# A change to a kernel

A Trainium2 kernel in Tile. Each change is traced through the code before it is run; then its result is given, and at the end why.

## The inputs

From the reference program:

~~~python
D_MODEL = 1024
BATCH = 1
SEQ = 256
DEPTH = 4
N_MIXERS = 3
N_GDN = (DEPTH + 2) // 3
N_SB = (DEPTH + 1) // 3
N_DSA = DEPTH // 3
D_FF = 2816
NORM_EPS = 1e-6
ROPE_THETA = 500000.0
Q_BLOCK = 128
GDN_HEADS = 8
GDN_HEAD_DIM = 128
GDN_DIM = GDN_HEADS * GDN_HEAD_DIM
GDN_CONV = 4
GDN_CHUNK = 64
GDN_IN = 4 * GDN_DIM + 2 * GDN_HEADS
SB_HEADS = 8
SB_HEAD_DIM = 128
SB_DIM = SB_HEADS * SB_HEAD_DIM
DSA_HEADS = 8
DSA_Q_RANK = 384
DSA_KV_RANK = 256
DSA_ROPE_DIM = 32
DSA_NOPE_DIM = 96
DSA_QK_DIM = DSA_ROPE_DIM + DSA_NOPE_DIM
DSA_V_DIM = 128
DSA_IDX_HEADS = 8
DSA_IDX_DIM = 64
DSA_TOPK_MAX = 256
DSA_IN = DSA_Q_RANK + DSA_KV_RANK + DSA_ROPE_DIM + DSA_IDX_DIM + DSA_IDX_HEADS
DEPTH_2 = 2
GLA_HEADS = 4
GLA_DK = 128
GLA_DV = 128
GLA_QK = GLA_HEADS * GLA_DK
GLA_V = GLA_HEADS * GLA_DV
GLA_GATE_RANK = 16
GLA_GATE_NORM = 16.0
GLA_CHUNK = 64
GMLP_GROUPS = 4
GMLP_GROUP_CH = 128
GMLP_WIDTH = GMLP_GROUPS * GMLP_GROUP_CH
GMLP_CHUNK = 128
MOBA_HEADS = 4
MOBA_HD = 128
def setup_inputs(seed=0):
    out = dict(first_inputs(seed))
    for name, value in second_inputs(seed + 1).items():
        if name != "x":
            out[name + "_2"] = value
    return out
def setup_inputs(seed=0):
    import zlib
    import numpy as np
    out = dict(_drawn_inputs(seed))
    spreads = {}
    factors = {'dsa_cq_norm': 3.186,
     'dsa_ckv_norm': 8.0,
     'dsa_kidx_norm': 3.281,
     'b_gate_2': 7.629,
     'gla_norm_w_2': 26.928,
     'gmlp_ln_g_2': 52.31,
     'gmlp_ln_b_2': 50.008,
     'gmlp_b_s_2': 2.996}
    for name, (base, spread) in spreads.items():
        noise = np.random.default_rng([zlib.crc32(name.encode()), seed]).standard_normal(out[name].shape)
        drawn = base * np.exp(spread * noise) if base else spread * noise
        out[name] = jnp.asarray(drawn.astype(out[name].dtype))
    for name, factor in factors.items():
        out[name] = (out[name] * factor).astype(out[name].dtype)
    return out
~~~

## The kernel

This version passes the check below. Parts that the changes do not touch are left out, as marked.

~~~python
from collections import deque
from contextlib import ExitStack, contextmanager
import numpy as np
import concourse.bacc as bacc
import concourse.bass as bass
import concourse.tile as tile
from concourse import mybir
from concourse.bass_utils import run_bass_kernel_spmd
from concourse.masks import make_identity
F32 = mybir.dt.float32
F32R = mybir.dt.float32r
I32 = mybir.dt.int32
AF = mybir.ActivationFunctionType
ALU = mybir.AluOpType
PSUM = bass.MemoryType.PSUM
P = 128
S = 256
D = 1024
NK = D // P
DFF = 2816
NCH = DFF // 256
EPS = 1e-6
SLOTS = 57
ST = 3
WB = 6
LN_EPS = 1e-5
ALPHA = 4**0.25
def pack(a):
    k, n = a.shape
    return a.reshape(k // P, P, n).transpose(1, 0, 2).reshape(P, -1)
def cols(v):
    return v.reshape(-1, P).T
class Params:
    def __init__(self):
        self.parts, self.at, self.n = [], {}, 0
    def add(self, name, a):
        assert a.shape[0] == P and a.ndim == 2
        self.parts.append(a)
        self.at[name] = (self.n, a.shape[1])
        self.n += a.shape[1]
def ffn_blocks(wgu, wdn):
    out = []
    for c in range(NCH):
        s = slice(c * 256, c * 256 + 256)
        u = slice(DFF + c * 256, DFF + c * 256 + 256)
        g = np.concatenate([wgu[:, s], wgu[:, u]], axis=1)
        out += [pack(g[:512]), pack(g[512:])]
        if c:
            out.append(pack(wdn[c * 256 - 256 : c * 256]))
    return out + [pack(wdn[DFF - 256 :])]
def rows(v):
    return np.broadcast_to(v.reshape(1, -1), (P, v.size))
def padded(w):
    return np.concatenate([w, np.zeros((w.shape[0], P - w.shape[1]), w.dtype)], axis=1)
def gdn_blocks(w, wo):
    z = lambda c: [pack(w[:512, c : c + 512]), pack(w[512:, c : c + 512])]
    out = z(3072) + [pack(padded(w[:, 4096:]))]
    for c in (1024, 1536, 2048, 0, 2560, 512, 3584):
        out += z(c)
    return out + [pack(wo[k * 256 : k * 256 + 256]) for k in range(4)]
def sb_blocks(w, wo):
    out = []
    for g in range(2):
        for t in (2, 0, 1):
            c = t * 1024 + g * 512
            out += [pack(w[:512, c : c + 512]), pack(w[512:, c : c + 512])]
    return out + [pack(wo[k * 256 : k * 256 + 256]) for k in range(4)]
def dsa_blocks(w, wuq, wqi, wuk, wuv, wo):
    v = np.concatenate([w[:, :384], w[:, 640:]], axis=1)
    out = [pack(v[:512]), pack(v[512:]), pack(w[:, 384:640]), pack(wqi)]
    out += [pack(wuq[:, :512]), pack(wuq[:, 512:]), pack(wuk), pack(wuv)]
    return out + [pack(wo[k * 256 : k * 256 + 256]) for k in range(4)]
def rope_tables(r):
    half = r // 2
    inv = np.float32(500000.0) ** (-np.arange(half, dtype=np.float32) * np.float32(2.0 / r))
    ang = np.arange(S, dtype=np.float32)[:, None] * inv[None, :].astype(np.float32)
    f = lambda z: z.astype(np.float32).reshape(2, P, half).transpose(1, 0, 2).reshape(P, 2 * half)
    return f(np.cos(ang)), f(np.sin(ang))
# ... lines 79 to 94 left out
STAGES = ["a0", "m0", "c0", "a1", "m1", "c1", "a2", "m2", "c2", "a3", "m3", "c3", "final", "s0", "s1"]
# ... lines 96 to 115 left out
def layout(i, stages):
# ... lines 117 to 124 left out
    for st in stages:
        l = int(st[1]) if st[0] in "acm" else 0
        if st[0] == "s":
            l = int(st[1])
# ... lines 129 to 135 left out
        elif st[0] in "ac":
            n = "ffn1" if st[0] == "a" else "ffn2"
            blocks += ffn_blocks(i[n + "_w_gu"][l], i[n + "_w_down"][l])
            gains.add(st, cols(i[n + "_norm"][l]))
        elif st[0] == "m":
# ... lines 141 to 148 left out
            elif l % 3 == 1:
                blocks += sb_blocks(i["sb_w_in"][j], i["sb_w_out"][j])
            else:
                n = ["w_in", "w_uq", "w_qidx", "w_uk", "w_uv", "w_out"]
                blocks += dsa_blocks(*[i["dsa_" + z][j] for z in n])
# ... lines 154 to 158 left out
    def __init__(self, b, n):
        self.n = n
        self.t = [b.t(2, S, dt=F32R) for _ in range(n // 2)] + [b.t(S, dt=F32R).unsqueeze(1) for _ in range(n % 2)]
    def __getitem__(self, i):
        p, k, s = i
        return self.t[k // 2][p, k % 2, s]
class Build:
    def __init__(self, nc, tc, ctx, dram, shapes, prm, gains):
# ... lines 167 to 169 left out
        pool = lambda name, **k: ctx.enter_context(tc.tile_pool(name=name, bufs=1, **k))
# ... lines 171 to 176 left out
        self.ident = self.cp.tile([P, P], F32, name="ident")
        make_identity(nc, self.ident)
        self.prm = self.cp.tile([P, prm.n], F32, name="prm")
        self.gains = self.cp.tile([P, max(gains.n, 1)], F32, name="gains")
        self.ones = self.cp.tile([P, P], F32, name="ones")
        nc.vector.memset(self.ones, 1.0)
        self.fetched, self.later = deque(), None
    def functions(self, name, after=None):
        z = self.nc.scalar.preload_act_table_set(name)
        self.tc.keep_in_program_order(z)
        self.behind(z, after)
        return z
    def exp_ln(self, after=None):
        return self.functions("natural_log_exp_and_others", after)
    @contextmanager
    def rank(self, p):
        now, self.tc.cur_priority = self.tc.cur_priority, p
        yield
        self.tc.cur_priority = now
    def behind(self, a, b):
        if b is not None:
            nosync = mybir.DependencyInfo(mybir.DependencyClass.NoSync, mybir.DependencyReason.DATA)
            self.tc.add_manual_dep(a.ins, b.ins.name, nosync, reason="order")
    def uid(self, s):
        self.n += 1
        return f"{s}_{self.n}"
    def par(self, name):
        o, n = self.prm_at[name]
        return self.prm[:, o : o + n]
    def sb(self, shape, tag, dt=F32, bufs=4):
        return self.ap.tile(shape, dt, tag=tag, name=self.uid(tag), bufs=bufs)
    def bank(self, tag):
        return self.ps.tile([P, 512], F32, tag=tag, name=self.uid(tag), bufs={"acc": 4}.get(tag, 2))
    def t(self, *shape, dt=F32):
        n = int(np.prod(shape))
        i = self.slots.popleft()
        t = self.ap.tile([P, 512], dt, tag=f"s{i}", name=self.uid(f"s{i}"), bufs=1)[:, :n]
        self.owner[t.tensor.name] = i
        if len(shape) == 1:
            return t
        names = "abc"[: len(shape)]
        return t.rearrange(f"p ({' '.join(names)}) -> p {' '.join(names)}", **dict(zip(names[1:], shape[1:])))
    def ts(self, k, *shape, dt=F32):
        return [self.t(*shape, dt=dt) for _ in range(k)]
    def free(self, *tiles):
        for t in tiles:
            if isinstance(t, (list, tuple)):
                self.free(*t)
            elif isinstance(t, Blocks):
                self.free(*t.t)
            else:
                self.slots.append(self.owner.pop(t.tensor.name))
    def fetch(self, n=1, x=lambda i: None):
        i = self.cur + len(self.fetched)
        w = self.widths[i]
        st = self.wp.tile([P, 2048], F32, tag="st", name=self.uid("st"), bufs=ST)
        src = self.d["w"][self.off : self.off + P * w].rearrange("(p w) -> p w", p=P)
        for z in range(n):
            q = slice(z * w // n, (z + 1) * w // n)
            self.nc.sync.dma_start(st[:, q], src[:, q])
            x(z)
        self.off += P * w
        self.fetched.append((st, w))
    def weights(self, a, b):
# ... lines 241 to 243 left out
        st, w = self.fetched.popleft()
        assert w == a * b, (w, a, b, self.cur)
        self.cur += 1
        if self.later and self.cur == 6:
            self.later()
        rows = []
        n = 1024 // b
        fine = self.cur <= 2
        for i in range(0, a, n):
            m = min(n, a - i) * b
            h = self.wp.tile([P, 1024], F32R, tag="wh", name=self.uid("wh"), bufs=WB)
            l = self.wp.tile([P, 1024], F32R, tag="wl", name=self.uid("wl"), bufs=WB)
            for o in range(0, m, 512):
                nc.scalar.copy(h[:, o : min(m, o + 512)], st[:, i * b + o : i * b + min(m, o + 512)])
            hold = self.holds.popleft() if self.holds else None
            e = nc.gpsimd if hold == "gpsimd" else nc.vector
            for o in range(0, m, 512 if fine else m):
                c = slice(o, min(m, o + 512) if fine else m)
                z = e.tensor_tensor(l[:, c], st[:, i * b + c.start : i * b + c.stop], h[:, c].bitcast(F32), ALU.subtract)
                if hold and hold != "gpsimd":
                    self.behind(z, hold)
            rows += [(h[:, z : z + b], l[:, z : z + b]) for z in range(0, m, b)]
        return rows
    def w2(self):
        return self.weights(4, 512) + self.weights(4, 512)
    def mm3(self, out, xh, xl, wh, wl, start, stop):
        mm = self.nc.tensor.matmul
        mm(out, xh, wh, start=start, stop=False)
        mm(out, xh, wl, start=False, stop=False)
        mm(out, xl, wh, start=False, stop=stop)
    def rsqrt(self, v, n):
        V = self.nc.vector
# ... lines 276 to 288 left out
    def rsqrt1(self, v):
        V = self.nc.vector
# ... lines 291 to 303 left out
    def split(self, x, g):
        H, L = Blocks(self, NK), Blocks(self, NK)
        o = self.gains_at[g][0]
        for k in range(NK):
            z, h, gk = x[k // 2][:, k % 2, :], H[:, k, :], self.gains[:, o + k : o + k + 1]
            self.nc.scalar.activation(h, z, AF.Copy, scale=gk)
            self.nc.vector.scalar_tensor_tensor(L[:, k, :], z, gk, h.bitcast(F32), ALU.mult, ALU.subtract)
        return H, L
    def sums(self, x, tag="tr"):
        nc = self.nc
        sq = self.ts(4, 2, S)
        for j in range(4):
            nc.scalar.activation(sq[j], x[j], AF.Square)
            if j:
                nc.gpsimd.tensor_tensor(sq[0], sq[0], sq[j], ALU.add)
        z = sq[0]
        nc.gpsimd.tensor_tensor(z[:, 0, :], z[:, 0, :], z[:, 1, :], ALU.add)
        ps = self.bank(tag)[:, 0:2]
        for t in range(2):
# ... lines 323 to 325 left out
    def norm(self, ps, p, tag="tr"):
        v = self.sb([P, 2], "msq")
        with self.rank(p):
            self.nc.vector.tensor_scalar(v, ps, 1.0 / D, EPS, ALU.mult, ALU.add)
            y = self.rsqrt(v, 2)
            r = [y[:, t : t + 1] for t in range(2)]
        with self.rank(self.mid):
            return r, self.along(r, tag)
    def xT(self, x):
        nc = self.nc
        H, L = Blocks(self, NK), Blocks(self, NK)
        def part(t):
            for c in range(2):
                ps = self.bank("tr")
                for j in range(4):
                    nc.tensor.transpose(ps[:, j * P : j * P + P], x[t][c][:, j * P : j * P + P], self.ident)
                at = lambda z, j: z.t[c * 2 + j][:, :, t * P : t * P + P]
                p = ps.rearrange("p (a b) -> p a b", a=4)
                for j in range(2):
                    nc.scalar.copy(at(H, j), p[:, 2 * j : 2 * j + 2, :])
                for j in range(2):
                    nc.vector.tensor_tensor(at(L, j), p[:, 2 * j : 2 * j + 2, :], at(H, j).bitcast(F32), ALU.subtract)
        self.finish = lambda: part(1)
        with self.rank(self.mark or self.tc.cur_priority):
            part(0)
        return H, L
    def along(self, r, tag="tr"):
        ps = self.bank(tag)[:, :S]
        for t in range(2):
            z = self.sb([P, P], "rr", bufs=2)
            self.nc.vector.tensor_scalar(z, self.ones, r[t], None, ALU.mult)
            self.nc.tensor.transpose(ps[:, t * P : t * P + P], z, self.ident)
        rb = self.t(S)
        self.nc.scalar.copy(rb, ps)
        return rb
    def accumulate(self, acc, pairs, first, last):
# ... lines 362 to 367 left out
        for i, a, t, c in order:
            if last and t and self.mark is None:
                self.mark = self.tc.cur_priority
            (hT, lT), (wh, wl) = pairs[i], ws[i][a]
            q = slice(t * P, t * P + P)
            s = slice(c * 512, c * 512 + 512)
            self.mm3(acc[t][c], hT[:, a, q], lT[:, a, q], wh[:, s], wl[:, s], first and i == 0 and a == 0, last and i == n - 1 and a == 1)
        self.free(*pairs)
    def accumulateT(self, acc, pairs, first, last):
# ... lines 377 to 383 left out
        for n, (i, a, j) in enumerate(order):
            if n == len(order) * 3 // 4:
                self.mid = self.tc.cur_priority
            (h, l), (wh, wl) = (z[:, a, :] for z in pairs[i]), ws[i][a]
            begin, end = first and (i, a) == rows[0], last and (i, a) == rows[-1]
            for f in range(2):
                out = acc[j][:, f * S : f * S + S]
                s = slice((2 * j + f) * P, (2 * j + f + 1) * P)
                mm(out, wh[:, s], h, start=begin and f == 0, stop=False, skip_group_check=True)
                mm(out, wh[:, s], l, start=False, stop=False, skip_group_check=True)
                mm(out, wl[:, s], h, start=False, stop=end, skip_group_check=True)
        self.free(*pairs)
    def accs(self):
        return [[self.bank("acc") for c in range(2)] for t in range(2)]
    def cols512(self, X, banks, first=False):
        XH, XL = X
        w = self.w2()
        order = [(k, t) for t in range(2) for k in range(NK)] if first else [(k, t) for k in range(NK) for t in range(2)]
        for i, (k, t) in enumerate(order):
            if i == len(order) // 2:
                self.mid = self.tc.cur_priority
            if first and i == 3:
                self.finish()
            wh, wl = w[k]
            q = slice(t * P, t * P + P)
            self.mm3(banks[t], XH[:, k, q], XL[:, k, q], wh, wl, k == 0, k == NK - 1)
    def ffn(self, x, st):
        nc = self.nc
        V, A = nc.vector, nc.scalar
        X = self.split(x, st)
# ... lines 414 to 444 left out
    def residual(self, x, pairs):
        acc = [self.bank("acc") for _ in range(4)]
        for j, p in enumerate(pairs):
            self.accumulateT(acc, p() if callable(p) else p, j == 0, j == 1)
        for j in range(4):
            self.nc.vector.tensor_tensor(x[j], acc[j].rearrange("p (a s) -> p a s", a=2), x[j], ALU.add)
        return x
    def feat4(self, X, tag="mm"):
        XH, XL = X
# ... lines 454 to 456 left out
        for k, (wh, wl) in enumerate(w):
            if k == NK // 2:
                self.mid = self.tc.cur_priority
            for f in range(4):
                out = banks[f // 2][:, f % 2 * S : f % 2 * S + S]
                s = slice(f * P, f * P + P)
                mm(out, wh[:, s], XH[:, k, :], start=k == 0 and f % 2 == 0, stop=False, skip_group_check=True)
                mm(out, wh[:, s], XL[:, k, :], start=False, stop=False, skip_group_check=True)
                mm(out, wl[:, s], XH[:, k, :], start=False, stop=k == NK - 1, skip_group_check=True)
        return banks
    def proj_tok(self, XH, XL, ws, out, t):
        for k in range(NK):
            s = slice(t * P, t * P + P)
            self.mm3(out, XH[:, k, s], XL[:, k, s], *ws[k], k == 0, k == NK - 1)
    def proj_feat(self, XH, XL, ws, out, f):
        for k in range(NK):
            wh, wl = ws[k]
            s = slice(f * P, f * P + P)
            mm = self.nc.tensor.matmul
            mm(out, wh[:, s], XH[:, k, :], start=k == 0, stop=False, skip_group_check=True)
            mm(out, wh[:, s], XL[:, k, :], start=False, stop=False, skip_group_check=True)
            mm(out, wl[:, s], XH[:, k, :], start=False, stop=k == NK - 1, skip_group_check=True)
    def feat2(self, X, w, hp, tag="mm"):
        b = self.bank(tag)
        for a in range(2):
            self.proj_feat(*X, w, b[:, a * S : a * S + S], hp * 2 + a)
        if hp == 0:
            self.mid = self.tc.cur_priority
        return b
    def gdn(self, x, st):
        nc, par = self.nc, self.par
        V, A, G_ = nc.vector, nc.scalar, nc.gpsimd
# ... lines 489 to 495 left out
        X = self.split(x, st)
        def zproj():
            banks = [self.bank("mm") for _ in range(2)]
            self.cols512(X, banks)
            return banks
        def silu(banks):
            zs = self.ts(2, 512)
            for t in range(2):
                A.activation(zs[t], banks[t], AF.Silu, scale=r[t])
            return zs
# ... lines 506 to 516 left out
        def qkv(kind, G, banks=None):
            out = []
            w = None if banks else self.w2()
            for hp in range(2):
                cv, c0 = self.ts(2, 2, S)
                b = banks[hp] if banks else self.feat2(X, w, hp)
                V.tensor_tensor(c0, b.rearrange("p (a s) -> p a s", a=2), bc(rb, 2), ALU.mult)
                for a in range(2):
# ... lines 525 to 530 left out
                z = A.activation(cv, cv, AF.Silu)
                self.behind(z, order[0])
                out.append(cv)
            order[0] = z
            return out
        at = lambda z, h, c: z[h // 2][:, h % 2, c * P : c * P + P]
        def tok(z, c):
            ps = self.bank("tr")
            for h in range(4):
                nc.tensor.transpose(hb(ps, h), at(z, h, c), self.ident)
            return ps
        def norms(ps, out):
            sq = self.t(4, P)
            A.activation(sq, hv(ps), AF.Square)
            V.tensor_reduce(out, sq, mybir.AxisListType.X, ALU.add)
            self.free(sq)
        k = [qkv(1, 0, first)]
        baT = self.t(S)
        A.copy(baT[0:16, :], b[0:16, :S])
        b = self.bank("tr")
        for t in range(2):
# ... lines 552 to 561 left out
        A.activation(e2, t2, AF.Abs)
        self.behind(A.activation(e2, e2, AF.Exp, scale=-1.0), z)
        A.activation(sp, e2, AF.Ln, bias=1.0)
        f = lambda z: z.rearrange("p t n -> p (t n)")
        V.scalar_tensor_tensor(f(sp), f(t2), 0.0, f(sp), ALU.max, ALU.add)
        self.behind(A.activation(ea, par(f"{st}_al"), AF.Exp), z)
        gb = self.sb([P, 2, 16], "gb")
        V.tensor_scalar(gb[:, :, 0:8], sp[:, :, 0:8], -1.0, None, ALU.mult)
# ... lines 570 to 578 left out
        E = {}
# ... lines 580 to 590 left out
        def solve(G):
# ... lines 592 to 596 left out
            for c in range(2):
                ps = tok(k[G], c)
                kt[G, c] = self.t(4, P)
                A.copy(kt[G, c], hv(ps))
                norms(ps, nv[:, c, :])
            V.tensor_scalar(nv, nv, EPS, None, ALU.add)
# ... lines 603 to 611 left out
            for c in range(2):
# ... lines 613 to 616 left out
                qk[G, c] = self.t(4, P)
                A.copy(qk[G, c], hv(ps))
                b1 = self.bank("tr")
                for h in range(4):
# ... lines 621 to 633 left out
            while s < 64:
# ... lines 635 to 644 left out
                if s < 32:
                    V.transpose(T, pu)
                    A.copy(Uc, pu)
                    nm.rotate()
                s *= 2
            for c in range(2):
                for z in halves:
                    A.copy(U[G, c][z, :, z], pu[z, 4 * c : 4 * c + 4])
            pt, ps, pu = b8(), b8(), b8()
            for c, h, i in tiles:
                nc.tensor.transpose(pt[:64, i, :], U[G, c][:64, h, :64], self.ident[:64, :64])
            A.copy(T[:64], pt[:64])
            for c, h, i in tiles:
                mm(ps[:64, i, :], am[c][64:, h, :64], U[G, c][64:, h, 64:], start=True, stop=True)
            A.copy(Uc[:64], ps[:64])
            for c, h, i in tiles:
                mm(pu[:64, i, :], T[:64, i, :], Uc[:64, i, :], start=True, stop=True)
            for c in range(2):
                A.copy(U[G, c][:64, :, 64:], pu[:64, 4 * c : 4 * c + 4])
            self.free(*nm, *am.values(), T, Uc)
        col = lambda z, c: last(z[:, c, :])
        def scan(G):
# ... lines 667 to 674 left out
            for h in range(4):
                mm(hb(ps, h), kt[G, 1][:, h, :], U[G, 1][:, h, :], start=True, stop=True)
            A.copy(wt, hv(ps))
            ps = self.bank("acc")
            for h in range(4):
# ... lines 680 to 682 left out
            for h in range(4):
                mm(hb(ps, h), kt[G, 0][:, h, :], u0[:, h, :], start=True, stop=True)
            A.copy(state, hv(ps))
            ps = self.bank("acc")
            for h in range(4):
# ... lines 688 to 706 left out
            for h in range(4):
                mm(hb(ps, h), qk[G, 0][:, h, :], u0[:, h, :], start=True, stop=True)
            A.copy(o0, hv(ps))
            ps = self.bank("acc")
            for h in range(4):
# ... lines 712 to 719 left out
        def gates(G, o, rq, late=None):
# ... lines 721 to 733 left out
            for t in range(2):
# ... lines 735 to 738 left out
                ps = self.bank("tr")
                with self.rank(late or self.tc.cur_priority):
                    for h in range(4):
                        nc.tensor.transpose(hb(ps, h), hb(z, h), self.ident)
# ... lines 743 to 757 left out
    def halves(self, ps, scale=None):
        nc = self.nc
        hT, lT = self.ts(2, 2, S, dt=F32R)
        f = lambda z: z.rearrange("p a b -> p (a b)")
        if scale is None:
            nc.scalar.copy(f(hT), ps)
            nc.vector.tensor_tensor(f(lT), ps, f(hT).bitcast(F32), ALU.subtract)
        else:
            nc.scalar.activation(f(hT), ps, AF.Copy, scale=scale)
            nc.vector.scalar_tensor_tensor(f(lT), ps, scale, f(hT).bitcast(F32), ALU.mult, ALU.subtract)
        return hT, lT
    def transpose_pair(self, get):
        ps = self.bank("tr")
        for a in range(2):
            for t in range(2):
                self.nc.tensor.transpose(ps[:, a * S + t * P : a * S + t * P + P], get(a, t), self.ident)
        return ps
    def stick(self, x, st):
        nc, par = self.nc, self.par
        V, A = nc.vector, nc.scalar
        mm = nc.tensor.matmul
        X = self.split(x, st)
        pairs = []
        def strict(z):
            v = z[:, 0:384].rearrange("p (a b) -> p a b", a=3)[:, 0:3:2, :]
            nc.gpsimd.affine_select(v, v, [[0, 2], [1, P]], ALU.is_gt, 0.0, base=0, channel_multiplier=-1)
        for G in range(2):
            banks = [self.bank("mm") for _ in range(2)]
# ... lines 786 to 789 left out
            w = self.w2()
            qb = [self.feat2(X, w, hp, "mm" if G else "acc") for hp in range(2)]
            if G == 0:
                r, rb = self.norm(ps, p)
# ... lines 794 to 796 left out
            for scale, dst in ((P**-0.5, q), (1.0, k)):
                w = self.w2() if dst is k else None
                for hp in range(2):
                    b = qb[hp] if dst is q else self.feat2(X, w, hp)
                    V.scalar_tensor_tensor(dst[hp], b.rearrange("p (a s) -> p a s", a=2), scale, rb.unsqueeze(1).to_broadcast([P, 2, S]), ALU.mult, ALU.mult)
            for hp in range(2):
                po = self.bank("tr")
                for a in range(2):
                    h = hp * 2 + a
                    z = self.bank("mm" if G else "acc")
                    mm(z[:, 0:256], k[hp][:, a, 0:P], q[hp][:, a, :], start=True, stop=False, skip_group_check=True)
                    mm(z[:, 256:384], k[hp][:, a, P:S], q[hp][:, a, P:S], start=False, stop=False, skip_group_check=True)
# ... lines 809 to 827 left out
    def rope(self, out, z, o, i, r, cos, sin):
        V = self.nc.vector
# ... lines 830 to 842 left out
    def soft(self, q, k, mask, scale, tag):
        V, A = self.nc.vector, self.nc.scalar
# ... lines 845 to 861 left out
    def weigh(self, out, p, v, tag):
        nc = self.nc
        mm = nc.tensor.matmul
        ps, pt = self.bank(tag)[:, 0:384], self.t(384)
        for i in range(3):
            nc.tensor.transpose(ps[:, i * P : i * P + P], p[:, i * P : i * P + P], self.ident)
        nc.scalar.copy(pt, ps)
        mm(out, v[0], pt[:, 0:S], start=True, stop=False, skip_group_check=True)
        mm(out[:, P:], v[1], pt[:, S:384], start=False, stop=True, skip_group_check=True)
        self.free(p, pt)
    def halvesT(self, get, n, g):
        nc = self.nc
        H, L = Blocks(self, n), Blocks(self, n)
        for j in range(n):
            ps = self.bank("tr")[:, :S]
            for t in range(2):
                nc.tensor.transpose(ps[:, t * P : t * P + P], get(t, j), self.ident)
            h, l = H[:, j, :], L[:, j, :]
            nc.scalar.activation(h, ps, AF.Copy, scale=g[:, j : j + 1])
            nc.vector.scalar_tensor_tensor(l, ps, g[:, j : j + 1], h.bitcast(F32), ALU.mult, ALU.subtract)
        return H, L
    def dsa(self, x, st):
        nc, par = self.nc, self.par
        V, A = nc.vector, nc.scalar
        mm = nc.tensor.matmul
        f2 = lambda z: z.rearrange("p a b -> p (a b)")
        X = self.split(x, st)
# ... lines 889 to 903 left out
        CH, CL = self.halvesT(lambda t, j: pr[t][:, j * P : j * P + P], 3, par(f"{st}_cq"))
# ... lines 905 to 907 left out
        KH, KL = self.halvesT(lambda t, j: pk[t][:, j * P : j * P + P], 2, par(f"{st}_ckv"))
# ... lines 909 to 922 left out
        for n, o, m in (("32", o32, 16), ("16", o16, 8)):
            at = 0 if m == 16 else 64
            v = lambda z: z.rearrange("p (k t h) -> p k t h", k=2, t=2)
            src, dst = v(self.prm[:, o : o + 4 * m]), v(tab[:, at : at + 4 * m])
            for t in range(2):
                V.tensor_scalar(dst[:, :, t, :], src[:, :, t, :], rq[t], None, ALU.mult)
                csq[n, t] = (dst[:, 0, t, :], dst[:, 1, t, :])
        ki = self.t(4, 64).rearrange("p (t a) b -> p t a b", t=2)
        krp = self.sb([P, 2, 32], "krp", bufs=1)
        wix = self.sb([P, 2, 8], "wix", bufs=1)
        for t in range(2):
            z = pr[t]
            V.scalar_tensor_tensor(ki[:, t, 1, :], z[:, 416:480], rn[:, 3 * t + 2 : 3 * t + 3], par(f"{st}_ki"), ALU.mult, ALU.mult)
            V.tensor_copy(ki[:, t, 0, 16:64], ki[:, t, 1, 16:64])
            self.rope(ki[:, t, 0:1, :], ki[:, t, 1:2, :], 0, 0, 16, cs("cos16", t), cs("sin16", t))
            V.tensor_copy(ki[:, t, 1, 0:16], ki[:, t, 0, 0:16])
            self.rope(krp[:, t : t + 1, :], z[:, 384:416].unsqueeze(1), 0, 0, 32, cs("cos32", t), cs("sin32", t))
            V.tensor_scalar(wix[:, t, :], z[:, 480:488], (8.0 * 64.0) ** -0.5, None, ALU.mult)
        self.free(pr, pk)
        def proj(H, L, w, t, out):
            n = H.n
            s = slice(t * P, t * P + P)
            for k in range(n):
                self.mm3(out, H[:, k, s], L[:, k, s], *w[k], k == 0, k == n - 1)
        kiT = self.t(S)
        ps = self.bank("tr")[:, :S]
        for t in range(2):
            nc.tensor.transpose(ps[:, t * P : t * P + P], ki[:, t].rearrange("p a b -> p (a b)"), self.ident)
        A.copy(kiT, ps)
        self.free(ki)
        w = self.weights(3, 512)
        qi = self.ts(2, 512)
        for t in range(2):
            b = self.bank("acc")
            proj(CH, CL, w, t, b)
            z = b.rearrange("p (h n) -> p h n", h=8)
            o = qi[t].rearrange("p (h n) -> p h n", h=8)
            A.activation(o[:, :, 16:], z[:, :, 16:], AF.Copy, scale=rq[t])
            self.rope(o, z, 0, 0, 16, *csq["16", t])
        qiT = self.ts(2, 2, S)
        for j in range(2):
            ps = self.transpose_pair(lambda a, t: qi[t][:, (2 * j + a) * P : (2 * j + a + 1) * P])
            A.copy(f2(qiT[j]), ps)
        self.free(qi)
        sc = self.t(384)
        for h in range(8):
            b = self.bank("acc")[:, 0:384]
            o = (h % 2) * 64
            z = qiT[h // 4][o : o + 64, h // 2 % 2, :]
            kk = kiT[o : o + 64, :]
            mm(b[:, 0:P], z[:, 0:P], kk[:, 0:P], start=True, stop=False, skip_group_check=True)
            mm(b[:, P:], z[:, P:S], kk, start=False, stop=True, skip_group_check=True)
            rl = self.t(384)
            A.activation(rl, b, AF.Relu)
            for t, s in enumerate((slice(0, P), slice(P, 384))):
                if h == 0:
                    V.tensor_scalar(sc[:, s], rl[:, s], wix[:, t, 0:1], None, ALU.mult)
                else:
                    V.scalar_tensor_tensor(sc[:, s], rl[:, s], wix[:, t, h : h + 1], sc[:, s], ALU.mult, ALU.add)
            self.free(rl)
        self.free(qiT, kiT)
        def causal(z, fill):
            v = z.rearrange("p (a b) -> p a b", a=3)[:, 0:3:2, :]
            nc.gpsimd.affine_select(v, v, [[0, 2], [-1, P]], ALU.is_ge, fill, base=0, channel_multiplier=1)
        self.holds += ["gpsimd"] * 8
        qT, kT = self.ts(4, 2, S), self.ts(4, 2, S)
        v = [self.ts(2, 512) for _ in range(2)]
        for G in range(2):
            w = self.weights(3, 512)
            q = self.ts(2, 512)
            for t in range(2):
                b = self.bank("mm")
                proj(CH, CL, w, t, b)
                z = b.rearrange("p (h n) -> p h n", h=4)
                o = q[t].rearrange("p (h n) -> p h n", h=4)
                A.activation(o[:, :, 0:96], z[:, :, 32:], AF.Copy, scale=rq[t])
                self.rope(o, z, 96, 0, 32, *csq["32", t])
            for j in range(2):
                ps = self.transpose_pair(lambda a, t: q[t][:, (2 * j + a) * P : (2 * j + a + 1) * P])
                A.copy(f2(qT[2 * G + j]), ps)
            self.free(q)
            if G == 0:
                rkb = self.along(rkv)
        self.free(CH, CL)
        ps = self.bank("tr")[:, :S]
        for t in range(2):
            nc.tensor.transpose(ps[0:32, t * P : t * P + P], krp[:, t, :], self.ident)
        for z in kT:
            A.copy(z[96:128, :, :], ps[0:32, :].unsqueeze(1).to_broadcast([32, 2, S]))
        w = self.weights(2, 768)
        for hp in range(4):
            b = self.bank("mm")
            for a in range(2):
                h = hp * 2 + a
                o = b[0:96, a * S : a * S + S]
                for k in range(2):
                    wh, wl = (z[:, h * 96 : h * 96 + 96] for z in w[k])
                    mm(o, wh, KH[:, k, :], start=k == 0, stop=False, skip_group_check=True)
                    mm(o, wh, KL[:, k, :], start=False, stop=False, skip_group_check=True)
                    mm(o, wl, KH[:, k, :], start=False, stop=k == 1, skip_group_check=True)
            V.tensor_tensor(kT[hp][0:96], b[0:96, :].rearrange("p (a b) -> p a b", a=2), rkb[0:96].unsqueeze(1).to_broadcast([96, 2, S]), ALU.mult)
        causal(sc, -1e38)
        for i in range(8):
            for t, s in enumerate((slice(0, P), slice(P, 384))):
                m8 = self.sb([P, 8], f"m8{t}")
                V.max(m8, sc[:, s])
                V.match_replace(sc[:, s], m8, sc[:, s], -3e38)
        mask = self.t(384)
        V.tensor_scalar(mask, sc, -2e38, -1e30, ALU.is_ge, ALU.mult)
        causal(mask, -1e30)
        self.free(sc)
        soft = lambda hp, tag: [self.soft(qT[hp][:, a, :], kT[hp][:, a, :], mask, P**-0.5, tag) for a in range(2)]
        ready = [soft(hp, "acc") for hp in range(2)]
        w = self.weights(2, 1024)
        for t in range(2):
            for c in range(2):
                b = self.bank("acc" if t else "mm")
                proj(KH, KL, [[z[:, c * 512 : c * 512 + 512] for z in i] for i in w], t, b)
                A.activation(v[t][c], b, AF.Copy, scale=rkv[t])
        self.free(KH, KL, rkb)
        pairs = []
        for hp in range(4):
            po = self.bank("tr")
            p = ready[hp] if hp < 2 else soft(hp, "mm")
            for a in range(2):
                h = slice((hp % 2 * 2 + a) * P, (hp % 2 * 2 + a + 1) * P)
                self.weigh(po[:, a * S : a * S + S], p[a], [v[t][hp // 2][:, h] for t in range(2)], "mm")
            pairs.append(self.halves(po))
            self.free(qT[hp], kT[hp])
        self.free(v, mask)
        return self.residual(x, [pairs[:2], pairs[2:]])
    def row(self, name):
        src = self.d[name]
        out = []
        q = self.nc.gpsimd if self.cur else self.nc.sync
        for c in range(0, src.shape[-1], 512):
            out.append(self.t(512))
            q.dma_start(out[-1], src[:, c : c + 512].to_broadcast([P, 512]))
        return out
    def final(self, x, rb):
        nc = self.nc
        o = self.gains_at["final"][0]
        for k in range(NK):
            z = x[k // 2][:, k % 2, :]
            nc.vector.scalar_tensor_tensor(z, z, self.gains[:, o + k : o + k + 1], rb, ALU.mult, ALU.mult)
        out = [self.ts(2, 512) for _ in range(2)]
        for t in range(2):
            for c in range(2):
                ps = self.bank("tr")
                for j in range(4):
                    nc.tensor.transpose(ps[:, j * P : j * P + P], x[c * 2 + j // 2][:, j % 2, t * P : t * P + P], self.ident)
                nc.scalar.copy(out[t][c], ps)
        self.free(x)
        return out
    def turns(self):
        nc = self.nc
        self.cosp, self.sinp = self.angles()
        self.cmask = self.cp.tile([P, 384], F32, name="cmask")
        nc.gpsimd.memset(self.cmask, 0.0)
        v = self.cmask.rearrange("p (a b) -> p a b", a=3)[:, 0:3:2, :]
        nc.gpsimd.affine_select(v, v, [[0, 2], [-1, P]], ALU.is_ge, -1e30, base=0, channel_multiplier=1)
    def angles(self):
        nc = self.nc
        V = nc.vector
        f = lambda z: z.rearrange("p a b -> p (a b)")
        pi = self.cp.tile([P, 2], I32, name="pos")
        nc.gpsimd.dma_start(pi, self.d["pos"])
        inv = self.cp.tile([P, 16], F32, name="inv")
        nc.gpsimd.dma_start(inv, self.d["inv"].to_broadcast([P, 16]))
        pf = self.cp.tile([P, 2], F32, name="posf")
        self.tc.keep_in_program_order(V.tensor_copy(pf, pi))
        ang = self.cp.tile([P, 2, 16], F32, name="ang")
        for t in range(2):
            V.tensor_scalar(ang[:, t, :], inv, pf[:, t : t + 1], None, ALU.mult)
        big = 12582912.0
        c1 = 6.28125
        c2 = round((2 * np.pi - c1) * 2**20) / 2**20
        c3 = float(2 * np.pi - c1 - c2)
        out = []
        for name, turn, shift in (("cosp", 0.25, np.pi / 2), ("sinp", 0.0, 0.0)):
            n = self.cp.tile([P, 2, 16], F32, name=name + "n")
            r = self.cp.tile([P, 2, 16], F32, name=name)
            V.tensor_scalar(n, ang, 1.0 / (2 * np.pi), turn, ALU.mult, ALU.add)
            V.tensor_scalar(n, n, big, None, ALU.add)
            V.tensor_scalar(n, n, big, None, ALU.subtract)
            V.scalar_tensor_tensor(f(r), f(n), -c1, f(ang), ALU.mult, ALU.add)
            V.scalar_tensor_tensor(f(r), f(n), -c2, f(r), ALU.mult, ALU.add)
            V.scalar_tensor_tensor(f(r), f(n), -c3, f(r), ALU.mult, ALU.add)
            if shift:
                V.tensor_scalar(r, r, shift, None, ALU.add)
            V.tensor_scalar(r, r, 3.1415925, -3.1415925, ALU.min, ALU.max)
            nc.scalar.activation(r, r, AF.Sin)
            out.append(r)
        return out
    def next(self, t, z):
        self.holds += [[None] * 2 + ["gpsimd"] * 2, [z] * 4][t]
    def deepnorm(self, x, acc, gname, bname):
        nc = self.nc
        V = nc.vector
        g, b = self.row(gname), self.row(bname)
        done = None
        for t in range(2):
            st = self.sb([P, 2, 6], "lnst")
            for c in range(2):
                z = V.scalar_tensor_tensor(x[t][c], x[t][c], ALPHA, acc[t][c], ALU.mult, ALU.add)
                self.behind(z, None if gname == self.end else done)
                V.bn_stats(st[:, c, :], x[t][c])
            mv = self.sb([P, 2], "lnmv")
            V.bn_aggr(mv, st)
            V.tensor_scalar(mv[:, 1:2], mv[:, 1:2], LN_EPS, None, ALU.add)
            rs = self.rsqrt1(mv[:, 1:2])
            for c in range(2):
                z = x[t][c]
                V.scalar_tensor_tensor(z, z, mv[:, 0:1], g[c], ALU.subtract, ALU.mult)
                done = V.scalar_tensor_tensor(z, z, rs, b[c], ALU.mult, ALU.add)
            self.next(t, done)
        self.free(g, b)
        return x
    def second(self, x, st, start):
        nc, par = self.nc, self.par
        V, A = nc.vector, nc.scalar
        mm = nc.tensor.matmul
        f2 = lambda z: z.rearrange("p a b -> p (a b)")
        X = self.split(x, "final") if start else self.xT(x)
        r, rb = (1.0, 1.0), None
        def tokproj(func):
            w = self.w2()
            dst = self.ts(2, 512)
            for t in range(2):
                b = self.bank("mm")
                self.proj_tok(*X, w, b, t)
                A.activation(dst[t], b, func, scale=r[t])
            return dst
        def scaled(z, b):
            if rb is None:
                return b
            V.tensor_tensor(f2(z), b, rb.unsqueeze(1).to_broadcast([P, 2, S]), ALU.mult)
            return f2(z)
        def featproj(func, tag="mm"):
            dst = self.ts(2, 2, S)
            for z, b in zip(dst, self.feat4(X, tag)):
                A.activation(f2(z), scaled(z, b), func)
            return dst
        v = self.ts(2, 512)
        banks = [self.bank("mm") for _ in range(2)]
        self.cols512(X, banks, not start)
        cos, sin = self.cosp, self.sinp
        if start:
            ps = self.sums(x)
        lr = self.bank("acc")
        self.proj_feat(*X, self.weights(8, P), lr[:, :S], 0)
        p = self.tc.cur_priority
        gb = [self.bank("acc") for _ in range(2)]
        self.cols512(X, gb)
        if start:
            r, rb = self.norm(ps, p)
            x = self.final(x, rb)
            cos, sin = (self.sb([P, 2, 16], n, bufs=1) for n in ("cosr", "sinr"))
            for t in range(2):
                V.tensor_scalar(cos[:, t], self.cosp[:, t], r[t], None, ALU.mult)
                V.tensor_scalar(sin[:, t], self.sinp[:, t], r[t], None, ALU.mult)
        for t in range(2):
            A.activation(v[t], banks[t], AF.Copy, scale=r[t])
        sg = self.ts(2, 512)
        for t in range(2):
            last = A.activation(sg[t], gb[t], AF.Silu, scale=r[t])
        lrT, gup = self.t(S), self.t(512)
        V.memset(lrT[0:17, :], 1.0)
        if start:
            V.tensor_tensor(lrT[0:16, :], lr[0:16, :S], rb[0:16], ALU.mult)
        else:
            A.copy(lrT[0:16, :], lr[0:16, :S])
        nc.gpsimd.dma_start(gup[0:17, :], self.d[f"{st}_gup"])
        la, e = self.ts(2, 512), self.ts(2, 512)
        self.exp_ln(last)
        for t in range(2):
            b = self.bank("acc")
            mm(b, lrT[0:17, t * P : t * P + P], gup[0:17, :], start=True, stop=True)
            A.activation(e[t], b, AF.Abs)
            A.activation(e[t], e[t], AF.Exp, scale=-1.0)
            A.activation(e[t], e[t], AF.Ln, bias=1.0)
            V.scalar_tensor_tensor(la[t], b, 0.0, e[t], ALU.min, ALU.subtract)
        self.free(lrT, gup, e)
        E1, E2, E3 = (self.ts(2, 2, S) for _ in range(3))
        bend = self.sb([P, 2, 8], "bend")
        dec = self.sb([P, 4, 4], "dec")
        for hp in range(2):
            b = self.bank("acc")
            for a in range(2):
                h = hp * 2 + a
                for t in range(2):
                    mm(b[:, a * S + t * P : a * S + t * P + P], la[t][:, h * P : h * P + P], par("tri16"), start=True, stop=True)
            g = lambda z: f2(z[hp])
            c64 = lambda z: z.rearrange("p (n c) -> p n c", c=64)
            A.activation(g(E1), b, AF.Exp)
            A.activation(g(E2), b, AF.Exp, scale=-1.0)
            V.tensor_copy(bend[:, hp, :], c64(b)[:, :, 63])
            V.tensor_tensor(c64(g(E3)), bend[:, hp, :].unsqueeze(2).to_broadcast([P, 8, 64]), c64(b), ALU.subtract)
            A.activation(g(E3), g(E3), AF.Exp)
        A.activation(dec.rearrange("p h c -> p (h c)"), f2(bend), AF.Exp)
        self.free(la)
        qd, ki, kd = self.ts(2, 2, S), self.ts(2, 2, S), self.ts(2, 4, P)
        w = self.w2()
        for hp in range(2):
            b = scaled(qd[hp], self.feat2(X, w, hp))
            V.scalar_tensor_tensor(f2(qd[hp]), b, P**-0.5, f2(E1[hp]), ALU.mult, ALU.mult)
        w = self.w2()
        for hp in range(2):
            b = scaled(ki[hp], self.feat2(X, w, hp))
            V.tensor_tensor(f2(E3[hp]), b, f2(E3[hp]), ALU.mult)
            V.tensor_tensor(f2(ki[hp]), b, f2(E2[hp]), ALU.mult)
            ps = self.transpose_pair(lambda a, t: E3[hp][:, a, t * P : t * P + P])
            A.copy(f2(kd[hp]), ps)
        self.free(E1, E2, E3)
        at = self.ts(2, 4, P)
        for t in range(2):
            b = self.bank("acc")
            for h in range(4):
                s = slice(t * P, t * P + P)
                mm(b[:, h * P : h * P + P], ki[h // 2][:, h % 2, s], qd[h // 2][:, h % 2, s], start=True, stop=True)
            nc.gpsimd.memset(at[t], 0.0)
            keep = par("chunk").bitcast(I32).unsqueeze(1).to_broadcast([P, 4, P])
            V.copy_predicated(at[t], keep, b.rearrange("p (h n) -> p h n", h=4))
        states = [None]
        for n in range(3):
            t, o = n // 2, (n % 2) * 64
            b = self.bank("acc")
            for h in range(4):
                mm(b[:, h * P : h * P + P], kd[h // 2][o : o + 64, h % 2 * 2 + t, :], v[t][o : o + 64, h * P : h * P + P], start=True, stop=True)
            s = self.t(512)
            if n == 0:
                A.copy(s, b)
            else:
                for h in range(4):
                    hh = slice(h * P, h * P + P)
                    V.scalar_tensor_tensor(s[:, hh], states[n][:, hh], dec[:, h, n : n + 1], b[:, hh], ALU.mult, ALU.add)
            states.append(s)
        for t in range(2):
            b = self.bank("acc")
            for h in range(4):
                hh = slice(h * P, h * P + P)
                mm(b[:, hh], at[t][:, h, :], v[t][:, hh], start=True, stop=False, skip_group_check=True)
                for c in range(2):
                    n = 2 * t + c
                    if n:
                        mm(b[c * 64 : c * 64 + 64, hh], qd[h // 2][:, h % 2, n * 64 : n * 64 + 64], states[n][:, hh], start=False, stop=True, skip_group_check=True)
            sq = self.t(4, P)
            A.activation(f2(sq), b, AF.Square)
            so = self.sb([P, 4], "gso")
            V.tensor_reduce(so, sq, mybir.AxisListType.X, ALU.add)
            self.free(sq)
            V.tensor_scalar(so, so, 1.0 / P, EPS, ALU.mult, ALU.add)
            ro = self.rsqrt(so, 4)
            for h in range(4):
                hh = slice(h * P, h * P + P)
                V.scalar_tensor_tensor(sg[t][:, hh], b[:, hh], ro[:, h : h + 1], sg[t][:, hh], ALU.mult, ALU.mult)
        self.free(at, v, qd, ki, kd, states[1:])
        pa = [self.halves(self.transpose_pair(lambda a, t: sg[t][:, (2 * j + a) * P : (2 * j + a + 1) * P]), par(f"{st}_on")) for j in range(2)]
        self.free(sg)
        (lg,), (lb,) = self.row(f"{st}_gmlp_ln_g"), self.row(f"{st}_gmlp_ln_b")
        ws = self.t(4, P)
        nc.gpsimd.dma_start(f2(ws), self.d[f"{st}_ws"])
        nc.gpsimd.affine_select(ws, ws, [[0, 4], [1, P]], ALU.is_ge, 0.0, base=0, channel_multiplier=-1)
        (bs,) = self.row(f"{st}_bs")
        bs = bs.rearrange("p (g n) -> p g n", g=4)
        qT, kT = self.ts(2, 2, S), self.ts(2, 2, S)
        for dst in (qT, kT):
            w = self.w2()
            q = self.ts(2, 512)
            for t in range(2):
                b = self.bank("mm")
                self.proj_tok(*X, w, b, t)
                z = b.rearrange("p (h n) -> p h n", h=4)
                o = q[t].rearrange("p (h n) -> p h n", h=4)
                A.activation(o[:, :, 32:], z[:, :, 32:], AF.Copy, scale=r[t])
                self.rope(o, z, 0, 0, 32, cos[:, t, :], sin[:, t, :])
            for j in range(2):
                ps = self.transpose_pair(lambda a, t: q[t][:, (2 * j + a) * P : (2 * j + a + 1) * P])
                A.copy(f2(dst[j]), ps)
            self.free(q)
        p = [self.soft(qT[h // 2][:, h % 2, :], kT[h // 2][:, h % 2, :], self.cmask, P**-0.5, "acc") for h in range(4)]
        v = tokproj(AF.Copy)
        pc = []
        for hp in range(2):
            po = self.bank("tr")
            for a in range(2):
                h = 2 * hp + a
                self.weigh(po[:, a * S : a * S + S], p[h], [z[:, h * P : h * P + P] for z in v], "acc")
            pc.append(self.halves(po))
        self.free(qT, kT, v)
        u = featproj(AF.Gelu)
        v = tokproj(AF.Gelu)
        for t in range(2):
            s6, mv = self.sb([P, 6], "ms6"), self.sb([P, 2], "mmv")
            V.bn_stats(s6, v[t])
            V.bn_aggr(mv, s6)
            V.tensor_scalar(mv[:, 1:2], mv[:, 1:2], LN_EPS, None, ALU.add)
            rs = self.rsqrt1(mv[:, 1:2])
            V.tensor_scalar(v[t], v[t], mv[:, 0:1], rs, ALU.subtract, ALU.mult)
            V.tensor_tensor(v[t], v[t], lg, ALU.mult)
            V.tensor_tensor(v[t], v[t], lb, ALU.add)
        pb = []
        for j in range(2):
            b, y = self.bank("acc"), self.t(2, 2, P)
            for t in range(2):
                for a in range(2):
                    g = 2 * j + a
# ... lines 1330 to 1363 left out
        acc = self.accs()
# ... lines 1365 to 1367 left out
        X = self.xT(x)
        acc = self.accs()
        def square(b):
            rl, o = self.ts(2, 512)
            A.activation(rl, b, AF.Relu)
            V.scalar_tensor_tensor(o, b, 0.0, rl, ALU.max, ALU.mult)
            self.free(rl)
            return o
# ... lines 1376 to 1395 left out
    def load(self, stages):
        nc = self.nc
        nc.gpsimd.dma_start(self.gains, self.d["gains"])
        x = self.ts(4, 2, S)
        part = lambda j: nc.sync.dma_start(x[j].rearrange("p a s -> p (a s)"), self.d["x"][:, j * 512 : j * 512 + 512])
        part(0)
        self.fetch(4, lambda i: i % 2 and part(1 + i // 2))
        self.fetch(4, lambda i: i == 1 and part(3))
        self.later = lambda: nc.sync.dma_start(self.prm, self.d["prm"])
        return x
    def store(self, x, stages):
        for t in range(2):
            for c, q in enumerate((self.nc.sync, self.nc.scalar)):
                q.dma_start(self.d["out"][t * P : t * P + P, c * 512 : c * 512 + 512], x[t][c])
    def run(self, stages):
        self.functions("silu_and_others")
        x = self.load(stages)
        self.end = f"{stages[-1]}_ln2_g"
        for i, st in enumerate(stages):
            if "s0" in stages and st == ("c3" if "c3" in stages else stages[0]):
                self.turns()
            if st[0] in "ac":
                x = self.ffn(x, st)
            elif st in ("m0", "m3"):
                x = self.gdn(x, st)
            elif st == "m1":
                x = self.stick(x, st)
            elif st == "m2":
                x = self.dsa(x, st)
            elif st != "final":
                x = self.second(x, st, stages[i - 1] == "final")
        assert self.cur == len(self.widths)
        self.store(x, stages)
def build(inputs, stages=STAGES):
# ... lines 1430 to 1439 left out
    d = {k: nc.dram_tensor(k, a.shape, mybir.dt.from_np(a.dtype), kind="ExternalInput").ap() for k, a in arrays.items()}
    d["out"] = nc.dram_tensor("out", (S, D), F32, kind="ExternalOutput").ap()
# ... lines 1442 to 1444 left out
def kernel(**inputs):
    nc, arrays = build(inputs)
    r = run_bass_kernel_spmd(nc, [arrays], core_ids=[0])
    return r.results[0]["out"].reshape(1, S, D)
~~~

## The check

Each version is built for the chip and then run in the instruction-level simulator with its race detector on. The run must end, and the outputs must be finite and agree with the reference within bounds. A version can fail by a data race, a semaphore race, a deadlock, NaN or inf, wrong values, a read of memory that it has not written, or a refusal by the build. The simulator fills memory that was never written with NaN and refuses most reads of bytes that still belong to an earlier tile. Tile gives a tile its slot at its first write; tiles of one tag take their slots in the order in which the code first writes them, while other ready work may be reordered; a deadlock over slots is found when the kernel is built.

## Change 1, to the kernel above

~~~diff
--- before.py
+++ after.py
@@ -1124,8 +1124,8 @@
         for t in range(2):
             st = self.sb([P, 2, 6], "lnst")
             for c in range(2):
-                z = V.scalar_tensor_tensor(x[t][c], x[t][c], ALPHA, acc[t][c], ALU.mult, ALU.add)
-                self.behind(z, None if gname == self.end else done)
+                z = (nc.gpsimd if t == 1 and c == 0 else V).scalar_tensor_tensor(x[t][c], x[t][c], ALPHA, acc[t][c], ALU.mult, ALU.add)
+                self.behind(z, None if gname == self.end or t * (1 - c) else done)
                 V.bn_stats(st[:, c, :], x[t][c])
             mv = self.sb([P, 2], "lnmv")
             V.bn_aggr(mv, st)
~~~

### Trace

1. The diff has one hunk, in `deepnorm`.
 - The first `scalar_tensor_tensor` of the residual goes to `nc.gpsimd` when `t == 1 and c == 0`, and stays on `V` for the other three pairs. Operands: out and in0 `x[t][c]`, scalar `ALPHA`, in1 `acc[t][c]`.
 - The `behind` target becomes None also when `t * (1 - c)` is nonzero, that is for t=1, c=0. No tag, shape or index changes.

2. Loop by hand.
 - t=0, c=0: `t * (1 - c)` = 0, engine V, `done` is None, so `behind` returns at once.
 - t=0, c=1: 0, V, `done` still None.
 - After t=0 the inner loop sets `done` to the second normalising instruction on V.
 - t=1, c=0: 1*(1-0) = 1, engine gpsimd, `behind(z, None)`.
 - t=1, c=1: 0, V, `behind(z, done)` unless `gname == self.end`.
 So in each `deepnorm` call exactly one instruction moves, `x[1][0] = x[1][0]*ALPHA + acc[1][0]`.

3. Does dropping the NoSync edge lose an ordering of data? The edge joined z to `done`, which writes `x[0][1]`. The moved instruction touches `x[1][0]` and `acc[1][0]`, which are different tiles. Data edges to `V.bn_stats(st[:, c, :], x[t][c])` come from Tile's access tracking, which emits the semaphores across engines. The ordering question closes: the removed edge carried scheduling only.

4. Where does `acc[1][0]` live? `deepnorm` receives `acc` as a parameter, and its call sites lie in omitted lines near 1364-1367 and 1376-1395. The printed lines nearby are `acc = self.accs()` twice, inside `second`. `accs` returns `[[self.bank("acc") for c in range(2)] for t in range(2)]`, and the `acc[t][c]` indexing in `deepnorm` has that shape. `accumulate` also takes `acc[t][c]` as a matmul output in `self.mm3(acc[t][c], ...)`. `bank` allocates `self.ps.tile([P, 512], F32, ...)`. The pool `ps` is made in omitted lines of `__init__`; still, matmul outputs go to these banks, and TensorE writes only to PSUM, so `ps` is a PSUM pool. Hence in1 of the moved instruction is a PSUM operand.

5. Might the omitted lines copy `acc` to SBUF before calling `deepnorm`? The unchanged code reads `acc[t][c]` once per pair with V, which is the ordinary evacuation of a bank; nothing else printed evacuates the `accs()` banks in `second`. A copy to SBUF tiles passed under the same index shape is conceivable in hidden lines, but nothing printed points to one, and `residual` shows the same style, reading `acc[j]` from PSUM directly in the addition.

6. Is GpSimd allowed that operand? The Trainium skill's PSUM page states that GpSimd can access PSUM neither for read nor write, and that any GpSimd op with a PSUM operand fails the back end's BIR verifier with "GPSIMD Instructions cannot access PSUM". The other gpsimd arithmetic in the file fits this: in `sums` it adds `sq` tiles that come from `self.ts`, and in `weights` the gpsimd choice for e subtracts `h` from `st`, all from SBUF pools. `nc.gpsimd.affine_select` likewise works on SBUF tiles. The engine is named explicitly rather than through `nc.any`, so Tile has no routing choice to make. The moved instruction therefore reads memory its engine cannot reach, and a refusal comes when the kernel is built.

7. Remaining places. `x[1][0]` is an SBUF slot from `self.t`, legal for GpSimd. `ALPHA` is a Python float, an immediate. Whether the gpsimd object's `scalar_tensor_tensor` builder exists and accepts these types is not shown; a lack of it would also end in the build. The values would be the same fp32 formula. `self.next(t, done)` still receives `done` from V's last instruction, so `holds` gets the same entries. The slot order of tags "lnst" and "lnmv" is untouched, as the first writes of `st` and `mv` remain on V.

8. Weighing: the only fault found is the PSUM operand on GpSimd in the t=1, c=0 trip. It is met on every schedule, before any instruction runs. No race or slot cycle stands ahead of it. The forecast is that the build refuses the kernel; the remaining doubt is the hidden call site of step 5.

Verdict before the run: the build refuses it (chance of passing: 3 in 100).

### Result

The version was refused by the build.

~~~text
ValueError: I-27585: Engine Pool is invalid for TensorScalarPtr instruction. Must be DVE. A scalar_tensor_tensor runs only on the Vector engine (DVE), and the compiler refuses the program. Use nc.vector.scalar_tensor_tensor
  line 1443, in build: Build(nc, tc, ctx, d, [b.shape[1] for b in blocks], prm, gains).run(stages)
  line 1426, in run: x = self.second(x, st, stages[i - 1] == "final")
  line 1367, in second: x = self.deepnorm(x, acc, f"{st}_ln1_g", f"{st}_ln1_b")
  line 1127, in deepnorm: z = (nc.gpsimd if t == 1 and c == 0 else V).scalar_tensor_tensor(x[t][c], x[t][c], ALPHA, acc[t][c], ALU.mult, ALU.add)
~~~

## Why change 1 failed

Another version passed the same check. Against the failing version:

~~~diff
--- before.py
+++ after.py
@@ -1124,9 +1124,17 @@
         for t in range(2):
             st = self.sb([P, 2, 6], "lnst")
             for c in range(2):
-                z = (nc.gpsimd if t == 1 and c == 0 else V).scalar_tensor_tensor(x[t][c], x[t][c], ALPHA, acc[t][c], ALU.mult, ALU.add)
-                self.behind(z, None if gname == self.end or t * (1 - c) else done)
-                V.bn_stats(st[:, c, :], x[t][c])
+                if gname != self.end and (t, c) == (1, 0):
+                    y = self.t(512)
+                    nc.scalar.copy(y, acc[t][c])
+                    nc.gpsimd.tensor_scalar(x[t][c], x[t][c], ALPHA, None, ALU.mult)
+                    nc.gpsimd.tensor_tensor(x[t][c], x[t][c], y, ALU.add)
+                    self.free(y)
+                else:
+                    z = V.scalar_tensor_tensor(x[t][c], x[t][c], ALPHA, acc[t][c], ALU.mult, ALU.add)
+                    self.behind(z, None if gname == self.end else done)
+                z = V.bn_stats(st[:, c, :], x[t][c])
+                self.behind(z, None if gname == self.end else done)
             mv = self.sb([P, 2], "lnmv")
             V.bn_aggr(mv, st)
             V.tensor_scalar(mv[:, 1:2], mv[:, 1:2], LN_EPS, None, ALU.add)
~~~

The message refuses the instruction type on the engine. In `deepnorm`, at t=1, c=0, the expression `(nc.gpsimd if t == 1 and c == 0 else V)` picks `nc.gpsimd`, and `scalar_tensor_tensor` is called on it. The message calls it a TensorScalarPtr instruction on Engine Pool and says "Must be DVE". The error arises while the kernel is being built, in the first `deepnorm` call of `second` (`f"{st}_ln1_g"`), the first time that trip is reached. The deciding rule, that a `scalar_tensor_tensor` runs only on the Vector engine, comes from the message.

A second bar stands behind it. `acc[1][0]` is, by the printed `accs` and `bank`, very likely a PSUM bank, and the Trainium skill's PSUM page says GpSimd cannot access PSUM. The message does not mention this.

The repair removes both bars. `nc.scalar.copy(y, acc[t][c])` moves the bank into an SBUF tile from `self.t(512)`, and the sum becomes `nc.gpsimd.tensor_scalar` and `nc.gpsimd.tensor_tensor` on SBUF operands; the other pairs, and in the call where `gname == self.end` this pair too, stay on `V`. That cures the refusal rather than hiding it. The `behind` on `V.bn_stats` is scheduling only.

On a chip. The build refuses this version, so no program exists and nothing reaches a chip.

The trace in hindsight. The outcome was right by another cause. Step 6 rested the refusal on the PSUM operand; the message names the opcode on Pool instead. That operand rule stands on the skill page, but whether the build would have raised it is not run. Step 7 came nearest, leaving open whether gpsimd's `scalar_tensor_tensor` "exists and accepts these types"; the result settles that Pool is invalid for it. Step 8 is false in "the only fault found is the PSUM operand": the engine itself is refused for this instruction. Steps 4 and 5 inferred call sites that lie in left-out lines; the message now prints one, `self.deepnorm(x, acc, ...)`, in `second`. The GpSimd read of PSUM named in step 6 is absent from the passing version, where ScalarE, or `V` when `gname == self.end`, reads the bank.

To carry over. When an instruction is moved to GpSimd, check first that this instruction may run on that engine (`scalar_tensor_tensor` may not), and then that none of its operands is in PSUM.
